# A change to a kernel

A Trainium2 kernel in Tile. Each change is traced through the code before it is run; then its result is given, and at the end why.

## The inputs

From the reference program:

~~~python
D_MODEL = 1024
BATCH = 1
SEQ = 256
DEPTH = 1
CHUNK = 64
N_META = 16
BLOCK = math.gcd(N_META, CHUNK)
N_MIXERS = 2
N_LAYERS_A = (DEPTH + N_MIXERS - 1) // N_MIXERS
N_LAYERS_B = DEPTH // N_MIXERS
EPS = 1e-6
D_FF = 2816
A_HEADS = 8
A_DK = D_MODEL // 2 // A_HEADS
A_DV = D_MODEL // A_HEADS
A_CONV = 4
A_QK = A_HEADS * A_DK
A_V = A_HEADS * A_DV
A_COLS = 2 * A_QK + 2 * A_V + 2 * A_HEADS
B_HEADS = 8
B_DK = 128
B_DV = D_MODEL // B_HEADS
B_F = B_HEADS * B_DK
B_I = B_HEADS * B_DV
B_COLS = 2 * B_F + 2 * B_I
DEPTH_2 = 2
N_A_LAYERS = DEPTH_2 // 2
N_B_LAYERS = DEPTH_2 - N_A_LAYERS
NEG_INF = -1e30
GDN_QK_HEADS = 8
GDN_V_HEADS = 16
GDN_HEAD_DIM = 128
GDN_QK_DIM = GDN_QK_HEADS * GDN_HEAD_DIM
GDN_V_DIM = GDN_V_HEADS * GDN_HEAD_DIM
GDN_CONV_DIM = 2 * GDN_QK_DIM + GDN_V_DIM
GDN_IN_DIM = GDN_CONV_DIM + GDN_V_DIM + 2 * GDN_V_HEADS
GDN_CONV_WIDTH = 4
GDN_CHUNK = 64
SWA_Q_HEADS = 16
SWA_KV_HEADS = 4
SWA_GROUP = SWA_Q_HEADS // SWA_KV_HEADS
SWA_WINDOW = 128
def setup_inputs(seed=0):
    out = dict(first_inputs(seed))
    for name, value in second_inputs(seed + 1).items():
        if name != "x":
            out[name + "_2"] = value
    return out
def setup_inputs(seed=0):
    import zlib
    import numpy as np
    out = dict(_drawn_inputs(seed))
    spreads = {}
    factors = {'a_conv_b': 3.451,
     'a_norm_w_2': 4.205,
     'a_out_norm_w_2': 6.774,
     'kv_norm_w_2': 8.0,
     'b_norm_w_2': 8.0,
     'b_sinks_2': 197.091,
     'ffn_norm_w_2': 4.184,
     'ffn_conv_b_2': 4.063,
     'final_norm_w_2': 22.533,
     'rel_bias_table_2': 3.201}
    for name, (base, spread) in spreads.items():
        noise = np.random.default_rng([zlib.crc32(name.encode()), seed]).standard_normal(out[name].shape)
        drawn = base * np.exp(spread * noise) if base else spread * noise
        out[name] = jnp.asarray(drawn.astype(out[name].dtype))
    for name, factor in factors.items():
        out[name] = (out[name] * factor).astype(out[name].dtype)
    return out
~~~

## The kernel

This version passes the check below. Parts that the changes do not touch are left out, as marked.

~~~python
import math
from contextlib import ExitStack, contextmanager
import numpy as np
import concourse.bass as bass
import concourse.tile as tile
from concourse import mybir
from concourse._compat import with_exitstack
F32 = mybir.dt.float32
F32R = mybir.dt.float32r
I32 = mybir.dt.int32
AF = mybir.ActivationFunctionType
ALU = mybir.AluOpType
# ... lines 13 to 15 left out
D = 1024
KD = 8
NM = 16
SEQ = 256
TT = NM + SEQ
KF = 22
EPS = 1e-6
# ... lines 23 to 30 left out
NCOL = WO_C + 1
# ... lines 32 to 37 left out
class Weave:
# ... lines 39 to 45 left out
    def step(self):
        while self.fillers:
            try:
                r = next(self.fillers[0])
# ... lines 50 to 52 left out
            if r is None:
# ... lines 54 to 57 left out
    def advance(self, c, pool):
        try:
            cost, lat = next(c[1])
# ... lines 61 to 71 left out
    def run(self, conc):
        while self.chains or self.active or self.delayed or self.fillers:
# ... lines 74 to 78 left out
            for pool in (self.delayed, self.active):
                for c in pool:
                    if pick is None and c[0] <= self.now:
                        pick = (c, pool)
            if pick is not None:
# ... lines 84 to 88 left out
def stack_kernel(ctx, tc, w, xt, cols, rows, gw, baw, rel, kc, kb, out, dbg=None, stop=None):
    nc = tc.nc
    V, S, P_, T_ = nc.vector, nc.scalar, nc.gpsimd, nc.tensor
    const = ctx.enter_context(tc.tile_pool(name="const", bufs=1))
    wraw = ctx.enter_context(tc.tile_pool(name="wraw", bufs=4))
    wspl = ctx.enter_context(tc.tile_pool(name="wspl", bufs=5))
    act_p = ctx.enter_context(tc.tile_pool(name="act", bufs=1))
    wk = ctx.enter_context(tc.tile_pool(name="wk", bufs=2))
    sm = ctx.enter_context(tc.tile_pool(name="sm", bufs=2))
    pp = ctx.enter_context(tc.tile_pool(name="pp", bufs=1, space=PSUM))
    rot = [0]
    def ps_mm(tag=None):
        if tag is None:
            rot[0] += 1
            tag = "st" if rot[0] % 3 == 0 else "mm"
        return pp.tile([128, 512], F32, name=tag, tag=tag, bufs=2 if tag == "st" else 4)
    def ps_ax():
# ... lines 106 to 114 stand in the diff
        hi = pool.tile([128, 1024], F32R, name="whi", tag="whi")
# ... lines 116 to 122 stand in the diff
        with tc.tile_pool(name="wx", bufs=3) as pool:
            state["extra"], state["end"] = pool, (first + tiles) // 8
            yield
            state["extra"] = None
    def ahead(hf):
        while state["next"] < NH and state["next"] <= hf:
            load_half(state["next"])
            state["next"] += 1
    def wtile(base, i):
        t = base + i
        hf = t // 8
        ahead(hf + 2)
        hi, lo = state["half"][hf]
        c = (t % 8) * 128
        return hi[:, c:c + 128], lo[:, c:c + 128]
    h = act_p.tile([128, KD, TT], F32, name="h")
    xh = act_p.tile([128, KD, TT], F32R, name="xh")
    xl = act_p.tile([128, KD, TT], F32R, name="xl")
    colt = const.tile([128, NCOL], F32, name="colt")
# ... lines 142 to 150 stand in the diff
    gd_mask = kct[:, K_GD:K_GD + 128]
# ... lines 152 to 158 stand in the diff
        tc.add_manual_dep(then.ins, first.ins.name,
                          mybir.DependencyInfo(mybir.DependencyClass.NoSync, mybir.DependencyReason.DATA),
                          reason="order")
    lastsilu = [None]
    background = []
    def gcol(i, k):
        return colt[:, G_COL + i * 8 + k:G_COL + i * 8 + k + 1]
    def mm3(ps, wt, x, first, last):
        hi, lo = wt
        xhh, xll = x
        T_.matmul(ps, hi, xhh, start=first, stop=False)
        T_.matmul(ps, hi, xll, start=False, stop=False)
        T_.matmul(ps, lo, xhh, start=False, stop=last)
    def proj_m(base, m, kt, rhs, T, tag=None):
        ps = ps_mm(tag)[:, :T]
# ... lines 174 to 180 stand in the diff
            for k in range(kt):
                xhh, xll = rhs(k)
                wts = [wtile(base, j * kt + k) for j in range(group)]
                for j in range(group):
                    T_.matmul(pss[j], wts[j][0], xhh, start=(k == 0), stop=False)
                for j in range(group):
# ... lines 187 to 192 stand in the diff
        for m in range(m, nm):
            evac(m, proj_m(base, m, kt, rhs, T))
    def rsqrt_dve(v, n, pool):
        y = pool.tile([128, n], F32, name="rq_y")
        t = pool.tile([128, n], F32, name="rq_t")
        V.tensor_scalar(out=t.bitcast(I32), in0=v.bitcast(I32), scalar1=1, scalar2=None,
                        op0=ALU.logical_shift_right)
        V.tensor_scalar(out=y.bitcast(I32), in0=t.bitcast(I32), scalar1=-1, scalar2=0x5f3759df,
                        op0=ALU.mult, op1=ALU.add)
        for _ in range(3):
            V.tensor_tensor(out=t, in0=v, in1=y, op=ALU.mult)
            V.tensor_tensor(out=t, in0=t, in1=y, op=ALU.mult)
            V.tensor_scalar(out=t, in0=t, scalar1=-0.5, scalar2=1.5, op0=ALU.mult, op1=ALU.add)
            V.tensor_tensor(out=y, in0=t, in1=y, op=ALU.mult)
        return y
    class Norm:
        def __init__(self, T):
            self.T = T
            self.acc = wk.tile([128, TT], F32, name="acc", tag="acc", bufs=2)
            self.n = 0
        def add(self, src, warm=True):
            a = self.acc[:, :self.T]
            if self.n == 0:
                S.activation(out=a, in_=src, func=AF.Square)
            else:
                sq = wk.tile([128, TT], F32, name="sq", tag="sq", bufs=3)
                S.activation(out=sq[:, :self.T], in_=src, func=AF.Square)
                if self.n < KD - 1:
                    V.tensor_tensor(out=a, in0=a, in1=sq[:, :self.T], op=ALU.add)
                else:
                    self.last = sq
            self.n += 1
# ... lines 225 to 261 stand in the diff
        V.scalar_tensor_tensor(out=xl[:, k, t0:], in0=hk, scalar=gcol(gi, k),
                               in1=xh[:, k, t0:].bitcast(F32), op0=ALU.mult, op1=ALU.subtract)
    def prep_full(k, gi, t0, rb):
        hk = h[:, k, t0:]
        T = TT - t0
        xn = wk.tile([128, TT], F32, name="xn", tag="sq", bufs=3)
        V.scalar_tensor_tensor(out=xn[:, :T], in0=hk, scalar=gcol(gi, k), in1=rb[:, :T],
# ... lines 269 to 274 stand in the diff
        S.copy(dh, src)
        V.tensor_tensor(out=dl, in0=src, in1=dh.bitcast(F32), op=ALU.subtract)
    def done(name):
        if dbg is not None and name in dbg:
            nc.sync.dma_start(out=dbg[name], in_=h)
        return stop == name
    def down(base, kt, rhs, T, t0, post, fin, group=0):
        if post is None:
            def evac(m, ps):
                V.tensor_tensor(out=h[:, m, t0:], in0=ps, in1=h[:, m, t0:], op=ALU.add)
                fin(m)
            proj(base, KD, kt, rhs, T, evac, group)
            return
        gi, half = post
        nrm = Norm(T)
        with tc.tile_pool(name="yg", bufs=1) as yp:
            yg = yp.tile([128, KD, TT], F32, name="yg")
            def evac(m, ps):
# ... lines 293 to 305 stand in the diff
            pend = {}
            def evac(m, ps):
                j = m // 2
                if background and m % 2 == 0:
                    background.pop(0)()
                t = wk.tile([128, TT], F32, name="fu", tag=f"fu{m % 2}", bufs=3 - m % 2)[:, :T]
                if conv is None:
                    V.tensor_tensor(out=t, in0=ps, in1=rb[:, :T], op=ALU.mult)
# ... lines 314 to 319 stand in the diff
                        V.scalar_tensor_tensor(out=t[:, d:], in0=ps[:, :T - d], scalar=wc(2 - d), in1=t[:, d:],
                                               op0=ALU.mult, op1=ALU.add)
                if m % 2 == 0:
                    S.activation(out=t, in_=t, func=AF.Silu)
                    pend[j] = t
                else:
# ... lines 326 to 332 stand in the diff
    for k in range(KD):
        prep(k, 0, 0)
    ahead(0)
    nc.sync.dma_start(out=kct, in_=kc)
    nc.gpsimd.dma_start(out=colt[:, 96:], in_=cols[:, 96:])
# ... lines 338 to 344 stand in the diff
        if m == KD - 1:
            for k in range(KD):
# ... lines 347 to 353 stand in the diff
        a = pool.tile([128, n], F32, name="lg_a")
        V.scalar_tensor_tensor(out=a, in0=x, scalar=-1.0, in1=x, op0=ALU.mult, op1=ALU.max)
        e = pool.tile([128, n], F32, name="lg_e")
        ins = S.activation(out=e, in_=a, func=AF.Exp, scale=-1.0)
        if dep is not None:
            after(dep, ins)
        V.tensor_scalar(out=a, in0=e, scalar1=2.0, scalar2=None, op0=ALU.add)
        V.reciprocal(a, a)
        y = pool.tile([128, n], F32, name="lg_y")
        V.tensor_tensor(out=y, in0=e, in1=a, op=ALU.mult)
        V.tensor_tensor(out=a, in0=y, in1=y, op=ALU.mult)
        V.tensor_scalar(out=e, in0=a, scalar1=1.0 / 17.0, scalar2=None, op0=ALU.mult)
        for d in (15, 13, 11, 9, 7, 5, 3):
            V.scalar_tensor_tensor(out=e, in0=e, scalar=1.0 / d, in1=a, op0=ALU.add, op1=ALU.mult)
        V.scalar_tensor_tensor(out=e, in0=e, scalar=1.0, in1=y, op0=ALU.add, op1=ALU.mult)
        return e
    n2 = Norm(SEQ)
    def fin(m):
        prep(m, 4, NM)
        if m == KD - 1:
            for k in range(KD):
                n2.add(h[:, k, NM:])
    with tc.tile_pool(name="ml", bufs=1) as mp, tc.tile_pool(name="mw", bufs=2) as mq, more_weights(base, 32 * KD):
        qk = mp.tile([128, 8, TT], F32, name="qk")
        va = mp.tile([128, 3, 8, 130], F32, name="va")
        hh = mp.tile([128, 8, SEQ], F32R, name="mhh")
        hl = mp.tile([128, 8, SEQ], F32R, name="mhl")
# ... lines 381 to 386 left out
        def ev_qk(m, ps):
            c = (4, 5, 6, 7, 0, 1, 2, 3)[m]
            zr = wk.tile([128, TT], F32, name="zr", tag="fu0", bufs=3)
            V.tensor_tensor(out=zr, in0=ps, in1=rb, op=ALU.mult)
            wc = lambda tap: colt[:, AC_W + tap * 8 + c:AC_W + tap * 8 + c + 1]
            y = wk.tile([128, TT], F32, name="cy", tag="fu1", bufs=2)
            S.activation(out=y, in_=zr, func=AF.Identity, scale=wc(3), bias=colt[:, AC_B + c:AC_B + c + 1])
            for d in (1, 2, 3):
                V.scalar_tensor_tensor(out=y[:, d:], in0=zr[:, :TT - d], scalar=wc(3 - d), in1=y[:, d:],
                                       op0=ALU.mult, op1=ALU.add)
            lastsilu[0] = S.activation(out=qk[:, c, :], in_=y, func=AF.Silu)
        def ev_v(m, ps):
            vr = wk.tile([128, TT], F32, name="vr", tag="fu0", bufs=3)
            V.tensor_tensor(out=vr, in0=ps, in1=rb, op=ALU.mult)
            pt = ps_ax()
            T_.transpose(pt[:, 0:128], vr[:, NM:NM + 128], ident)
            T_.transpose(pt[:, 128:256], vr[:, NM + 128:], ident)
            T_.transpose(pt[:16, 256:384], vr[:, 0:NM], ident)
            S.copy(va[:, 1:3, m, 0:128], pt[:, 0:256].rearrange("p (a b) -> p a b", a=2))
            S.copy(va[:16, 0, m, 0:128], pt[:16, 256:384])
        proj(base, 4, KD, xrhs(0), TT, ev_v, group=4)
        def vp(m):
            ev_v(m, proj_m(base, vpos[m], KD, xrhs(0), TT))
        def kqp(m):
            ev_qk(m, proj_m(base, kqpos[m], KD, xrhs(0), TT))
# ... lines 412 to 415 left out
        psg = ps_ax()
        for k in range(KD):
            mm3(psg[:16, :TT], (gwh[:, k, :], gwl[:, k, :]), (xh[:, k, :], xl[:, k, :]), k == 0, k == KD - 1)
        gr = mp.tile([16, TT], F32, name="gr")
        V.tensor_tensor(out=gr, in0=psg[:16, :TT], in1=rb[:16, :], op=ALU.mult)
        kqp(0)
        vp(4)
        pgt = ps_ax()
        for i, (o, n) in enumerate(((0, 128), (NM, 128), (NM + 128, 128))):
            T_.transpose(pgt[:, i * 16:i * 16 + 16], gr[:, o:o + n], ident[:16, :16])
        V.tensor_tensor(out=g_sb, in0=pgt[:, 0:48].rearrange("p (a b) -> p a b", a=3),
                        in1=rowt[:, 0:16].unsqueeze(1).to_broadcast([128, 3, 16]), op=ALU.add)
# ... lines 428 to 432 left out
        V.tensor_scalar(out=fx, in0=fx, scalar1=0.0, scalar2=None, op0=ALU.min)
        V.scalar_tensor_tensor(out=lff, in0=lg, scalar=-2.0, in1=fx, op0=ALU.mult, op1=ALU.add)
        kqp(1)
        vp(5)
        psf = ps_ax()
        T_.matmul(psf[:16, 0:8], tri[:16, :16], lf[:16, 0, :], start=True, stop=True)
        T_.matmul(psf[:, 8:16], tri, lf[:, 1, :], start=True, stop=False)
        T_.matmul(psf[:, 8:16], ones[:16, :], lf[:16, 0, :], start=False, stop=True)
        T_.matmul(psf[:, 16:24], tri, lf[:, 2, :], start=True, stop=False)
        T_.matmul(psf[:, 16:24], ones, lf[:, 1, :], start=False, stop=False)
        T_.matmul(psf[:, 16:24], ones[:16, :], lf[:16, 0, :], start=False, stop=True)
# ... lines 444 to 446 left out
        V.scalar_tensor_tensor(out=G_[:16, 0, :], in0=psf[:16, 0:8], scalar=-1.0, in1=g_sb[:16, 0, 0:8],
                               op0=ALU.mult, op1=ALU.add)
        V.scalar_tensor_tensor(out=G_[:, 1:3, :], in0=psf[:, 8:24].rearrange("p (a b) -> p a b", a=2), scalar=-1.0,
                               in1=g_sb[:, 1:3, 0:8], op0=ALU.mult, op1=ALU.add)
        kqp(2)
        vp(6)
        pst = ps_ax()
# ... lines 454 to 456 left out
        gt = mp.tile([8, TT], F32, name="gt")
        V.tensor_copy(gt, pst[:8, :TT])
        mt = mp.tile([8, TT], F32, name="mt")
        V.tensor_tensor_scan(out=mt, data0=gt, data1=gt, initial=0.0, op0=ALU.max, op1=ALU.max)
        kqp(3)
        vp(7)
        psm = ps_ax()
        for i in range(2):
            T_.transpose(psm[:, i * 8:i * 8 + 8], mt[:, NM + i * 128:NM + i * 128 + 128], ident[:8, :8])
# ... lines 466 to 470 left out
        def sc(hd):
# ... lines 472 to 474 left out
            pa = ps_ax()
            for i in range(2):
                T_.matmul(pa[:, i * 128:i * 128 + 128], M_[:, i, hd:hd + 1].to_broadcast([128, 128]), ident,
                          start=True, stop=True)
            T_.matmul(pa[:16, 256:512], kh[:, 0:NM], qh[:, NM:], start=True, stop=True)
            wx = mq.tile([128, 384], F32, name="wx", tag="wx", bufs=3)
            V.scalar_tensor_tensor(out=wx[:, 0:256], in0=pa[:, 0:256], scalar=G_[:, 1, hd:hd + 1],
                                   in1=ml_mask, op0=ALU.subtract, op1=ALU.max)
            V.scalar_tensor_tensor(out=wx[:, 256:384], in0=pa[:, 128:256], scalar=G_[:, 2, hd:hd + 1],
                                   in1=ml_mask[:, 0:128], op0=ALU.subtract, op1=ALU.max)
            exp_after(S.activation(out=wx, in_=wx, func=AF.Exp, scale=-1.0))
            wm = mq.tile([16, 256], F32, name="wm", tag="wm", bufs=3)
            exp_after(S.activation(out=wm, in_=pa[:16, 0:256], func=AF.Exp, scale=-1.0, bias=G_[:16, 0, hd:hd + 1]))
            pq = ps_mm()
            T_.matmul(pq[:, 0:256], kh[:, NM:NM + 128], qh[:, NM:], start=True, stop=True)
            T_.matmul(pq[:, 256:384], kh[:, NM + 128:], qh[:, NM + 128:], start=True, stop=True)
            V.scalar_tensor_tensor(out=wm, in0=pa[:16, 256:512], scalar=0.125, in1=wm, op0=ALU.mult, op1=ALU.mult)
            V.scalar_tensor_tensor(out=wx, in0=pq[:, 0:384], scalar=0.125, in1=wx, op0=ALU.mult, op1=ALU.mult)
            wms[hd], wxs[hd] = wm, wx
        def num(hd):
# ... lines 495 to 502 left out
            dn = sm.tile([128, 2], F32, name="dn", tag="dn")
# ... lines 504 to 506 left out
            V.reciprocal(dn, dn)
            hb = mq.tile([128, 2, 128], F32, name="hb", tag="hb")
            for i in range(2):
                S.activation(out=hb[:, i, :], in_=pnv[:, i, 0:128], func=AF.Copy, scale=dn[:, i:i + 1])
            pns[hd] = hb
        def fin_head(hd):
            hb = pns.pop(hd)
            pt = ps_ax()
# ... lines 515 to 518 left out
            split(hh[:, hd, :], hl[:, hd, :], y)
        def ogp(m):
            ps = proj_m(base, ogpos[m], KD, xrhs(NM), SEQ)
            t = wk.tile([128, TT], F32, name="ot", tag="fu0", bufs=3)
            V.tensor_tensor(out=t[:, :SEQ], in0=ps, in1=rb[:, NM:], op=ALU.mult)
            og = mq.tile([128, SEQ], F32, name="og", tag="og", bufs=6)
            S.activation(out=og, in_=t[:, :SEQ], func=AF.Tanh, scale=0.5)
# ... lines 526 to 530 left out
        V.tensor_tensor(out=em, in0=F_, in1=M_, op=ALU.add)
        exp_after(S.activation(out=em, in_=em, func=AF.Exp, scale=-1.0))
        V.tensor_scalar(out=em, in0=em, scalar1=2.0, scalar2=None, op0=ALU.mult)
        sc(0)
        sc(1)
        for i in range(8):
            num(i)
            if i % 2 == 0 and i < 8:
                ogp(4 + i // 2)
            if i + 2 < 8:
                sc(i + 2)
            if i:
                fin_head(i - 1)
        fin_head(7)
        base += 24 * KD
        down(base, 8, lambda k: (hh[:, k, :], hl[:, k, :]), SEQ, NM, (3, False), fin, group=4)
# ... lines 547 to 553 stand in the diff
    def zero(i, j):
        nc.gpsimd.dma_start(out=xyd[i][:, 2 * j:2 * j + 2, :].rearrange("p a (b c) -> p (a b) c", c=128),
# ... lines 556 to 568 stand in the diff
            return gp.tile([128, SEQ], F32, name="u1k", tag="u1k", bufs=58)
        def unit_r():
            return gp.tile([128, SEQ], F32R, name="u1k", tag="u1k", bufs=58)
        Vn = gp.tile([128, 2, 16, 128], F32, name="Vn")
        bat = unit()
        nc.gpsimd.dma_start(out=bat, in_=baw.rearrange("p a b -> p (a b)"))
        bah, bal = unit_r(), unit_r()
        split(bah, bal, bat)
        bah = bah.rearrange("p (a b) -> p a b", a=KD)
        bal = bal.rearrange("p (a b) -> p a b", a=KD)
        r16 = [gp.tile([128, 4, 128], F32, name=f"R16_{i}") for i in range(2)]
        for r in r16:
# ... lines 581 to 587 stand in the diff
            for d in (1, 2, 3):
                V.scalar_tensor_tensor(out=y[:, d:], in0=ps[:, :SEQ - d], scalar=wc(3 - d), in1=y[:, d:],
                                       op0=ALU.mult, op1=ALU.add)
# ... lines 591 to 597 stand in the diff
            sq = wk.tile([128, TT], F32, name="sq", tag="sq", bufs=3)
            S.activation(out=sq[:, :SEQ], in_=dst, func=AF.Square)
            fill.later(sumsq(m, sq), 4.5)
        def sumsq(m, sq):
            for i in range(2):
                T_.matmul(pss[:, i * 16 + m:i * 16 + m + 1], sq[:, i * 128:i * 128 + 128], ones[:, 0:1],
                          start=True, stop=True)
            fill.mark("q", m)
            yield 0.43, 0.0
        def qkp(m):
            ps = ps_mm()[:, :SEQ]
            for k in range(KD):
                mm3(ps, wtile(base, m * KD + k), xrhs(NM)(k), k == 0, k == KD - 1)
                yield
            ev_qk(m, ps)
        def vp(m):
            ps = ps_mm(None if m < 8 else "st")[:, :SEQ]
            b0 = base + (128 + m * KD if m < 8 else 192 + (2 + m) * KD)
            for k in range(KD):
                mm3(ps, wtile(b0, k), xrhs(NM)(k), k == 0, k == KD - 1)
                yield
            y = conv4(16 + m, ps)
            if m < 8:
                lastsilu[0] = S.activation(out=y, in_=y, func=AF.Silu)
            else:
                t = wk.tile([128, TT], F32, name="vs", tag="fu1", bufs=2)[:, :SEQ]
                S.activation(out=t, in_=y, func=AF.Tanh, scale=0.5)
# ... lines 625 to 628 left out
        def vt(m, y):
            pt = ps_ax()
            for i in range(2):
                T_.transpose(pt[:, i * 128:i * 128 + 128], y[:, i * 128:i * 128 + 128], ident)
            for i in range(2):
                S.activation(out=Vn[:, i, m, :], in_=pt[:, i * 128:i * 128 + 128], func=AF.Copy,
                             scale=(nk if m < 8 else nkh)[:, i, m // 2:m // 2 + 1])
# ... lines 636 to 639 left out
        def gates():
            psb = ps_ax()
            for k in range(KD):
                mm3(psb[:32, :SEQ], (bah[:, k, :], bal[:, k, :]), xrhs(NM)(k), k == 0, k == KD - 1)
            S.copy(bar, psb[:32, :SEQ])
            yield 2.6, 2.0
            pbt = ps_ax()
# ... lines 647 to 666 left out
        def norms():
            psv = pss[:, 0:32].rearrange("p (a b) -> p a b", a=2)
            V.tensor_scalar(out=ssk, in0=psv[:, :, 0:8], scalar1=EPS, scalar2=None, op0=ALU.add)
            V.tensor_scalar(out=nq2, in0=psv[:, :, 8:16], scalar1=EPS, scalar2=4.0 * 128.0 * EPS,
                            op0=ALU.add, op1=ALU.mult)
            sskf = ssk.rearrange("p a b -> p (a b)")
            rk = rsqrt_dve(sskf, 16, gp)
            V.tensor_tensor(out=nk.rearrange("p a b -> p (a b)"), in0=sskf, in1=rk, op=ALU.mult)
            V.tensor_scalar(out=nkh, in0=nk, scalar1=0.5, scalar2=None, op0=ALU.mult)
            V.reciprocal(rk2.rearrange("p a b -> p (a b)"), sskf)
            fill.mark("n")
            yield 0.0, 0.0
        def gates2():
# ... lines 680 to 688 left out
            ex(out=bt, in_=bab[:, :, 0:16], func=AF.Exp, scale=-1.0)
            btf = bt.rearrange("p a b -> p (a b)")
            V.tensor_scalar(out=btf, in0=btf, scalar1=1.0, scalar2=None, op0=ALU.add)
            V.reciprocal(btf, btf)
# ... lines 693 to 698 left out
            pgc = ps_ax()
            for i in range(2):
                T_.matmul(pgc[:, i * 16:i * 16 + 16], tri, gg[:, i, :], start=True, stop=True)
            T_.matmul(pgc[:, 32:48], ones, gg[:, 0, :], start=True, stop=True)
            V.tensor_copy(gc, pgc[:, 0:32].rearrange("p (a b) -> p a b", a=2))
            V.tensor_tensor(out=gx, in0=pgc[:, 32:48], in1=gc[:, 0, :], op=ALU.subtract)
# ... lines 705 to 710 left out
        def zp(m):
            ps = ps_mm("st")[:, :SEQ]
            b0 = base + 192 + (m if m < 10 else m + 8) * KD
            for k in range(KD):
                mm3(ps, wtile(b0, k), xrhs(NM)(k), k == 0, k == KD - 1)
                yield
            t = wk.tile([128, TT], F32, name="zt", tag="fu1", bufs=2)[:, :SEQ]
            S.activation(out=t, in_=ps, func=AF.Tanh, scale=0.5)
# ... lines 719 to 722 left out
        def stage1(q8):
            kt, qt = kT.pop(q8), qT.pop(q8)
            pk = ps_mm("mm")
            T_.matmul(pk[:, 0:256], kt[:, 0:128], kt, start=True, stop=True)
            T_.matmul(pk[:, 256:384], kt[:, 128:256], kt[:, 128:256], start=True, stop=True)
            pq = ps_mm("mm")
            T_.matmul(pq[:, 0:256], kt[:, 0:128], qt, start=True, stop=True)
            T_.matmul(pq[:, 256:384], kt[:, 128:256], qt[:, 128:256], start=True, stop=True)
            U, A[q8], N21[q8] = [unit(), unit()], [unit(), unit(), unit()], unit()
            for j in range(2):
                vh = 2 * q8 + j
                pg = ps_ax()
# ... lines 735 to 738 left out
                for i in range(2):
                    V.scalar_tensor_tensor(out=dc[:, i * 256:i * 256 + 128], in0=pg[:, i * 128:i * 128 + 128],
                                           scalar=gc[:, i, vh:vh + 1], in1=gd_mask, op0=ALU.subtract, op1=ALU.min)
                ex(out=dc[:, 128:256], in_=pg[:, 128:256], func=AF.Exp, bias=gx[:, vh:vh + 1])
# ... lines 743 to 748 left out
                c0 = 4 * (q8 % 4) + 2 * j
                nc.sync.dma_start(out=ud[q8 // 4][:, c0:c0 + 2, :], in_=U[j])
# ... lines 751 to 760 left out
        def invert(hf):
            B = gp.tile([128, 16, 16], F32, name="B", tag="B", bufs=1)
            for a, src in enumerate(diag(ud[hf], 16)):
# ... lines 764 to 775 left out
            S.copy(Y, X.rearrange("p i j -> p j i"))
            for a, dst in enumerate(diag(xyd[hf], 32)):
# ... lines 778 to 780 left out
        def levels(q8):
            u = [unit(), unit()]
            for j in range(2):
                c0 = 4 * (q8 % 4) + 2 * j
                nc.sync.dma_start(out=u[j], in_=ud[q8 // 4][:, c0:c0 + 2, :])
# ... lines 786 to 793 left out
            def us(g, r0, nr, c0, ncl):
                return u[g // 2][r0:r0 + nr, (g % 2) * 128 + c0:(g % 2) * 128 + c0 + ncl]
# ... lines 796 to 820 left out
            for b in (32, 96):
                S.copy(r32[b:b + 32], pr[b:b + 32, 0:128].rearrange("p (g n) -> p g n", g=4))
# ... lines 823 to 840 left out
            S.copy(r64[64:128], pr[64:128, 0:256].rearrange("p (g n) -> p g n", g=4))
# ... lines 842 to 848 left out
        def solve(q8, Y):
# ... lines 850 to 854 left out
            for j in range(2):
                vh = 2 * q8 + j
                T_.matmul(pw[:, j * 128:j * 128 + 128], Y[:, 2 * j], Vn[:, 0, vh, :], start=True, stop=True)
                S.activation(out=pc[:, 2 * j, :], in_=pw[:, j * 128:j * 128 + 128], func=AF.Copy,
                             scale=cc[:, 0, vh:vh + 1])
# ... lines 860 to 864 left out
            V.tensor_tensor(out=Vn[:, 1, 2 * q8:2 * q8 + 2, :], in0=Vn[:, 1, 2 * q8:2 * q8 + 2, :],
                            in1=pw2[:, 0:256].rearrange("p (a b) -> p a b", a=2), op=ALU.subtract)
            yield 0.43, 1.0
            pw3 = ps_mm("mm")
            for j in range(2):
                vh = 2 * q8 + j
                T_.matmul(pw3[:, j * 128:j * 128 + 128], Y[:, 2 * j + 1], Vn[:, 1, vh, :], start=True, stop=True)
                S.activation(out=pc[:, 2 * j + 1, :], in_=pw3[:, j * 128:j * 128 + 128], func=AF.Copy,
                             scale=cc[:, 1, vh:vh + 1])
            yield 0.43, 1.0
            yield from outp(q8, pc)
        def outp(q8, pc):
            aa = A.pop(q8)
            po = ps_mm("mm")
            ss = sm.tile([128, 4], F32, name="ss", tag="ss")
# ... lines 880 to 890 left out
            rv = sm.tile([128, 4], F32, name="rv", tag="rv")
# ... lines 892 to 895 left out
            ro = rsqrt_dve(rv, 4, sm)
            for g in range(4):
                S.activation(out=ob[g], in_=po[:, g * 128:g * 128 + 128], func=AF.Copy, scale=ro[:, g:g + 1])
# ... lines 899 to 902 left out
            for j in range(2):
# ... lines 904 to 906 left out
                V.scalar_tensor_tensor(out=y, in0=pt[:, j * 256:j * 256 + 256], scalar=colt[:, WO_C:WO_C + 1],
# ... lines 908 to 911 left out
            fill.mark("h", q8)
        base_o = base + 48 * KD
        def op_first():
            pss = [ps_mm("st")[:, :SEQ], ps_mm("st")[:, :SEQ], ps_ax()[:, :SEQ], ps_ax()[:, :SEQ]]
            for k in range(16):
                while ("h", k // 2) not in fill.done:
                    yield ("h", k // 2)
                for j in range(4):
                    mm3(pss[j], wtile(base_o, j * 16 + k), (hhs[k], hls[k]), k == 0, k == 15)
                    yield
            for j in range(4):
# ... lines 923 to 930 stand in the diff
                       ([("g",)], front(0)), ([("s", 0)], invert(0)), ([("s", 0)], front(1)),
                       ([("s", 1), ("i", 0)], invert(1))]
        fill.chains += [([("i", q8 // 4)] + ([("h", q8 - 2)] if q8 > 1 else []), levels(q8)) for q8 in range(8)]
        fill.run(4)
        for m in range(4, KD):
            ev_o(m, proj_m(base_o, m, 16, lambda k: (hhs[k], hls[k]), SEQ))
# ... lines 937 to 955 stand in the diff
        nc.gpsimd.dma_start(out=relt, in_=rel)
        kbt = ap_.tile([33, 384], F32, name="kbt")
        nc.gpsimd.dma_start(out=kbt, in_=kb)
        msk = ap_.tile([16, 384], F32, name="msk")
        nc.gpsimd.dma_start(out=msk, in_=bass.AP(tensor=kb.tensor, offset=kb.offset + 32 * 384,
                                                 ap=[[0, 16], [1, 384]]))
        pb = ps_ax()
        T_.matmul(pb[:16, 0:384], relt, kbt[:32, :], start=True, stop=True)
        bv = ap_.tile([16, 384], F32, name="bv")
        V.tensor_tensor(out=bv, in0=pb[:16, 0:384], in1=msk, op=ALU.add)
        dv_ = dr.tile([128, 16, 384], F32, name="dv_")
# ... lines 967 to 973 left out
        hh = ap_.tile([128, 8, SEQ], F32R, name="ahh")
        hl = ap_.tile([128, 8, SEQ], F32R, name="ahl")
        def ev_kv(m, ps):
            if m < 2:
                V.tensor_tensor(out=kk[:, m, :], in0=ps, in1=rb[:, :SEQ], op=ALU.mult)
            else:
                t = wk.tile([128, TT], F32, name="vtt", tag="fu0", bufs=3)[:, :SEQ]
                S.copy(t, ps)
                pt = ps_ax()
                for i in range(2):
                    T_.transpose(pt[:, i * 128:i * 128 + 128], t[:, i * 128:i * 128 + 128], ident)
                for i in range(2):
                    S.activation(out=vt[:, i, (m - 2) * 128:(m - 2) * 128 + 128], in_=pt[:, i * 128:i * 128 + 128],
                                 func=AF.Copy, scale=rt[:, i:i + 1])
        proj(base, 4, KD, xrhs(NM), SEQ, ev_kv, group=4)
        base += 4 * KD
        for k in range(KD):
            prep(k, 8, NM)
        qts, pts = {}, {}
        def qp(m):
            ps = proj_m(base, m, KD, xrhs(NM), SEQ)
            qt = aq.tile([128, SEQ], F32, name="qt", tag="qt", bufs=2)
            V.tensor_tensor(out=qt, in0=ps, in1=rb[:, :SEQ], op=ALU.mult)
# ... lines 997 to 999 left out
        def sco(m):
            qt = qts.pop(m)
            h0 = hq_of(m, 0)
            mx = sm.tile([128, 2, 2], F32, name="mx", tag="mx")
# ... lines 1004 to 1020 left out
            nm = sm.tile([128, 2, 2], F32, name="nm", tag="nm")
            dn = sm.tile([128, 2, 2], F32, name="adn", tag="adn", bufs=3)
            es = sm.tile([128, 2, 2], F32, name="es", tag="es")
            for hf in range(2):
# ... lines 1025 to 1027 left out
                V.tensor_scalar(out=nm[:, hf, :], in0=mx[:, hf, :], scalar1=sk, scalar2=-1.0,
                                op0=ALU.max, op1=ALU.mult)
                S.activation(out=s[:, 0:128], in_=s[:, 0:128], func=AF.Exp, bias=nm[:, hf, 0:1],
                             accum_out=dn[:, hf, 0:1])
                S.activation(out=s[:, 128:384], in_=s[:, 128:384], func=AF.Exp, bias=nm[:, hf, 1:2],
                             accum_out=dn[:, hf, 1:2])
                S.activation(out=es[:, hf, :], in_=nm[:, hf, :], func=AF.Exp, bias=sk)
            V.tensor_tensor(out=dn, in0=dn, in1=es, op=ALU.add)
            V.reciprocal(dn, dn)
            pts[m] = (ss, dn)
        def pv(m):
            ss, dn = pts.pop(m)
            pTs = []
            for hf in range(2):
                pt = ps_ax()
# ... lines 1043 to 1045 left out
                S.copy(pT, pt[:, 0:384])
# ... lines 1047 to 1062 left out
            px = ps_ax()
            for i in range(2):
                T_.transpose(px[:, i * 128:i * 128 + 128], on[:, i * 128:i * 128 + 128], ident)
            S.copy(hh[:, m, :], px[:, 0:256])
            V.tensor_tensor(out=hl[:, m, :], in0=px[:, 0:256], in1=hh[:, m, :].bitcast(F32), op=ALU.subtract)
        qp(0)
        sco(0)
        qp(1)
        sco(1)
        for m in range(8):
            if m + 2 < 8:
                qp(m + 2)
# ... lines 1075 to 1093 stand in the diff
                               op0=ALU.mult, op1=ALU.mult)
        nc.sync.dma_start(out=out[:, k, :], in_=o)
def _tiles(wm, order):
    k, m = wm.shape
    t = wm.reshape(k // 128, 128, m // 128, 128).transpose(2, 0, 1, 3)
    return t[order].reshape(-1, 128, 128)
def _buckets():
    n = np.arange(128)
    nf = np.maximum(n, 1).astype(np.float32)
    large = 16 + (np.log(nf / np.float32(16)) / np.float32(math.log(8.0)) * np.float32(16)).astype(np.int32)
    return np.where(n < 16, n, np.minimum(large, 31))
def layout(inputs):
    f = lambda n: np.asarray(inputs[n])
    x, meta = f("x"), f("meta_tokens")
    xt = np.concatenate([meta, x[0]], 0).T.reshape(8, 128, TT).transpose(1, 0, 2)
    ff = [m for j in range(KF) for m in (j, KF + j)]
# ... lines 1110 to 1113 left out
    gi = f("a_w_in_2")[0]
# ... lines 1115 to 1117 left out
    parts += [_tiles(gi[:, :6144], [*range(8, 16), *range(8), *range(16, 24), *range(32, 42), *range(24, 32), *range(42, 48)]),
              _tiles(f("a_w_out_2")[0], d8)]
    parts += [_tiles(up[0], ff), _tiles(dn[0], d8)]
    hp = [hh for j in range(4) for hh in (j, 4 + j)] + [hh for j in range(4) for hh in (8 + j, 12 + j)]
    wq = f("b_w_q_2")[0].reshape(D, 16, 64)[:, hp].reshape(D, D)
    wo2 = f("b_w_o_2")[0].reshape(16, 64, D)[hp].reshape(D, D)
# ... lines 1124 to 1133 left out
    col = lambda a: a.reshape(-1, 128).T
# ... lines 1135 to 1140 left out
    cols = np.concatenate(cl, 1)
    rows = np.concatenate([f("a_gate_b")[0], f("a_dt_bias_2")[0], f("a_a_log_2")[0], f("b_sinks_2")[0]])[None]
    gw = ai[:, 3072:].reshape(8, 128, 16).transpose(1, 0, 2)
    baw = gi[:, 6144:].reshape(8, 128, 32).transpose(1, 0, 2)
# ... lines 1145 to 1158 left out
    arrs = {"w": w, "xt": xt, "cols": cols, "rows": rows, "gw": gw, "baw": baw, "rel": f("rel_bias_table_2"),
            "kc": kc, "kb": kb}
    return {n: np.ascontiguousarray(a, dtype=a.dtype) for n, a in arrs.items()}
def kernel(**inputs):
# ... lines 1163 to 1171 left out
    with tile.TileContext(nc) as tc:
        stack_kernel(tc, args["w"], args["xt"], args["cols"], args["rows"], args["gw"], args["baw"], args["rel"],
# ... lines 1174 to 1176 left out
    return np.ascontiguousarray(o.transpose(2, 1, 0).reshape(1, SEQ, D))
~~~

## The check

Each version is built for the chip and then run in the instruction-level simulator with its race detector on. The run must end, and the outputs must be finite and agree with the reference within bounds. A version can fail by a data race, a semaphore race, a deadlock, NaN or inf, wrong values, a read of memory that it has not written, or a refusal by the build. The simulator fills memory that was never written with NaN and refuses most reads of bytes that still belong to an earlier tile. Tile gives a tile its slot at its first write; tiles of one tag take their slots in the order in which the code first writes them, while other ready work may be reordered; a deadlock over slots is found when the kernel is built. The race detector takes semaphore waits and drains, with what follows from them, as order. Queue order serves between TensorE's matmuls and transposes, except in the row-tile case below; on another engine it does not order a compute instruction's write after an earlier compute instruction's read, whatever the distance. It also counts as data races, when nothing orders them, two engines on one PSUM bank and 32-partition quadrant, reads included; two matmuls from different row tiles of one tiling mode into one bank and quadrant; and two Pool instructions in which different Q7 cores both read or both write the same 16 partitions, the cores being counted from each operand's start partition. A wait on an engine's compute instruction covers its earlier compute instructions. Most reads of SBUF or PSUM bytes last written under another tensor's name are refused, padding included.

## Change 1, to the kernel above

~~~diff
--- before.py
+++ after.py
@@ -106,9 +106,17 @@
         return pp.tile([128, 512], F32, name="ax", tag="ax", bufs=2)
     state = {"next": 0, "half": {}, "extra": None, "end": 0}
     NH = 2 * w.shape[0]
-    def load_half(u, eng=None):
+    def load_half(u):
         raw = wraw.tile([128, 1024], F32, name="raw", tag="raw")
-        (eng or nc.sync).dma_start(out=raw, in_=w[u // 2, :, (u % 2) * 1024:(u % 2) * 1024 + 1024])
+        c0 = (u % 2) * 1024
+        if u == 0:
+            nc.sync.dma_start(out=raw[:, 0:512], in_=w[0, :, 0:512])
+            nc.sync.dma_start(out=h[:, 2:4, :], in_=xt[:, 2:4, :])
+            nc.sync.dma_start(out=raw[:, 512:], in_=w[0, :, 512:1024])
+            nc.sync.dma_start(out=h[:, 4:6, :], in_=xt[:, 4:6, :])
+            nc.sync.dma_start(out=h[:, 6:8, :], in_=xt[:, 6:8, :])
+        else:
+            nc.sync.dma_start(out=raw, in_=w[u // 2, :, c0:c0 + 1024])
         pool = wspl
         if state["extra"] is not None and u < state["end"] and u % 8 in (1, 4, 7):
             pool = state["extra"]
@@ -116,7 +124,9 @@
         S.copy(hi[:, 0:512], raw[:, 0:512])
         S.copy(hi[:, 512:], raw[:, 512:])
         lo = pool.tile([128, 1024], F32R, name="wlo", tag="wlo")
-        V.tensor_tensor(out=lo, in0=raw, in1=hi.bitcast(F32), op=ALU.subtract)
+        for c in ((0, 512), (512, 1024)) if u == 0 else ((0, 1024),):
+            V.tensor_tensor(out=lo[:, c[0]:c[1]], in0=raw[:, c[0]:c[1]], in1=hi[:, c[0]:c[1]].bitcast(F32),
+                            op=ALU.subtract)
         state["half"][u] = (hi, lo)
     @contextmanager
     def more_weights(first, tiles):
@@ -142,9 +152,7 @@
     kct = const.tile([128, NKC], F32, name="kct")
     rowt = const.tile([128, 64], F32, name="rowt")
     nc.sync.dma_start(out=h[:, 0:2, :], in_=xt[:, 0:2, :])
-    nc.sync.dma_start(out=colt[:, 0:96], in_=cols[:, 0:96])
-    for k in range(2, KD, 2):
-        nc.sync.dma_start(out=h[:, k:k + 2, :], in_=xt[:, k:k + 2, :])
+    nc.scalar.dma_start(out=colt[:, 0:96], in_=cols[:, 0:96])
     ident = kct[:, K_ID:K_ID + 128]
     tri = kct[:, K_TRI:K_TRI + 128]
     ml_mask = kct[:, K_ML:K_ML + 256]
@@ -152,7 +160,8 @@
     ones = const.tile([128, 128], F32, name="ones")
     V.memset(ones, 1.0)
     epsc = const.tile([128, 2], F32, name="epsc")
-    V.memset(epsc, EPS)
+    V.memset(epsc[:, 0:1], EPS)
+    V.memset(epsc[:, 1:2], 4.0 * EPS)
     dm0 = const.tile([128, 1], F32, name="dm0")
     S.activation(out=dm0, in_=epsc[:, 0:1], func=AF.Silu)
     def after(first, then):
@@ -174,7 +183,7 @@
         for k in range(kt):
             mm3(ps, wtile(base, m * kt + k), rhs(k), k == 0, k == kt - 1)
         return ps
-    def proj(base, nm, kt, rhs, T, evac, group=0):
+    def proj(base, nm, kt, rhs, T, evac, group=0, mid=None):
         m = 0
         if group:
             pss = [ps_mm()[:, :T] for _ in range(group)]
@@ -187,6 +196,8 @@
                     T_.matmul(pss[j], wts[j][1], xhh, start=False, stop=False)
                 for j in range(group):
                     T_.matmul(pss[j], wts[j][0], xll, start=False, stop=(k == kt - 1))
+            if mid is not None:
+                mid()
             for j in range(group):
                 evac(j, pss[j])
             m = group
@@ -225,37 +236,45 @@
             if self.n == 4 and warm:
                 d = sm.tile([128, 1], F32, name="dmy", tag="dmy")
                 S.activation(out=d, in_=a[:, 0:1], func=AF.Sqrt)
-        def finish(self, half=False, act=True):
+        def columns(self, act=True):
             T = self.T
             offs = (0, NM, NM + 128) if T == TT else (0, 128)
             n = len(offs)
-            c = 4.0 if half else 1.0
             sd = sm.tile([128, 3], F32, name="sd", tag="sd")
             pa = ps_ax()
             for i, o in enumerate(offs):
                 T_.matmul(pa[:, i:i + 1], self.acc[:, o:o + 128], ones[:, 0:1], start=True, stop=True)
-            V.tensor_scalar(out=sd[:, :n], in0=pa[:, :n], scalar1=c / D, scalar2=c * EPS,
-                            op0=ALU.mult, op1=ALU.add)
+            V.tensor_scalar(out=sd[:, :n], in0=pa[:, :n], scalar1=1.0 / D, scalar2=EPS, op0=ALU.mult, op1=ALU.add)
             ps = ps_ax()
             for i, o in enumerate(offs):
                 T_.matmul(ps[:, i:i + 1], self.last[:, o:o + 128], ones[:, 0:1], start=True, stop=True)
-            V.scalar_tensor_tensor(out=sd[:, :n], in0=ps[:, :n], scalar=c / D, in1=sd[:, :n],
+            V.scalar_tensor_tensor(out=sd[:, :n], in0=ps[:, :n], scalar=1.0 / D, in1=sd[:, :n],
                                    op0=ALU.mult, op1=ALU.add)
-            if act:
-                S.activation(out=sd[:, :n], in_=sd[:, :n], func=AF.Sqrt)
-                rt = sm.tile([128, 3], F32, name="rt", tag="rt", bufs=3)
-                V.reciprocal(rt[:, :n], sd[:, :n])
-            else:
-                rt = rsqrt_dve(sd[:, :n], n, sm)
+            if not act:
+                return rsqrt_dve(sd[:, :n], n, sm)
+            S.activation(out=sd[:, :n], in_=sd[:, :n], func=AF.Sqrt)
+            rt = sm.tile([128, 3], F32, name="rt", tag="rt", bufs=3)
+            V.reciprocal(rt[:, :n], sd[:, :n])
+            return rt
+        def spread(self, rt):
             pb = ps_ax()
-            for i, o in enumerate(offs):
-                wd = NM if (T == TT and i == 0) else 128
+            for i, (o, wd) in enumerate(((0, NM), (NM, 128), (NM + 128, 128))):
                 T_.matmul(pb[:, o:o + wd], rt[:, i:i + 1].to_broadcast([128, 128]), ident[:, :wd],
                           start=True, stop=True)
             rb = wk.tile([128, TT], F32, name="rb", tag="rb", bufs=2)
-            S.copy(rb[:, :T], pb[:, :T])
-            self.pb = pb
-            return rt, rb
+            S.copy(rb, pb[:, :TT])
+            return rb
+        def finish(self, half=False):
+            T = self.T
+            c = 4.0 if half else 1.0
+            ps = ps_ax()[:, :T]
+            T_.matmul(ps, ones, self.acc[:, :T], start=True, stop=False)
+            T_.matmul(ps, ones, self.last[:, :T], start=False, stop=True)
+            sd = wk.tile([128, TT], F32, name="sd", tag="sq", bufs=3)[:, :T]
+            S.activation(out=sd, in_=ps, func=AF.Sqrt, scale=c / D, bias=epsc[:, int(half):int(half) + 1])
+            rb = wk.tile([128, TT], F32, name="rb", tag="rb", bufs=2)
+            V.reciprocal(rb[:, :T], sd)
+            return rb
     def prep(k, gi, t0):
         hk = h[:, k, t0:]
         S.activation(out=xh[:, k, t0:], in_=hk, func=AF.Identity, scale=gcol(gi, k))
@@ -269,6 +288,9 @@
                                op0=ALU.mult, op1=ALU.mult)
         S.copy(xh[:, k, t0:], xn[:, :T])
         V.tensor_tensor(out=xl[:, k, t0:], in0=xn[:, :T], in1=xh[:, k, t0:].bitcast(F32), op=ALU.subtract)
+    def rescale(gi, t0, rb):
+        for k in range(KD):
+            prep_full(k, gi, t0, rb)
     def xrhs(t0):
         return lambda k: (xh[:, k, t0:], xl[:, k, t0:])
     def split(dh, dl, src):
@@ -293,13 +315,13 @@
                 nrm.add(ps)
                 S.activation(out=yg[:, m, :T], in_=ps, func=AF.Identity, scale=gcol(gi, m))
             proj(base, KD, kt, rhs, T, evac, group)
-            _, rb = nrm.finish(half)
+            rb = nrm.finish(half)
             for m in range(KD):
                 t = wk.tile([128, TT], F32, name="t1", tag="t1", bufs=2)
-                V.tensor_tensor(out=t[:, :T], in0=yg[:, m, :T], in1=(nrm.pb if m < 2 else rb)[:, :T], op=ALU.mult)
+                V.tensor_tensor(out=t[:, :T], in0=yg[:, m, :T], in1=rb[:, :T], op=ALU.mult)
                 V.tensor_tensor(out=h[:, m, t0:], in0=h[:, m, t0:], in1=t[:, :T], op=ALU.add)
                 fin(m)
-    def ffn(base, T, t0, rb, conv, post, fin, group=4):
+    def ffn(base, T, t0, rb, conv, post, fin, group=4, gi=None):
         with tc.tile_pool(name="hid", bufs=1) as hp, more_weights(base, 66 * KD):
             hh = hp.tile([128, KF, T], F32R, name="hh")
             hl = hp.tile([128, KF, T], F32R, name="hl")
@@ -314,6 +336,10 @@
                 else:
                     c = j + KF * (m % 2)
                     wc = lambda tap: colt[:, FC_W + conv * 132 + tap * 44 + c:FC_W + conv * 132 + tap * 44 + c + 1]
+                    if m < group:
+                        zr = wk.tile([128, TT], F32, name="zr", tag="sq", bufs=3)[:, :T]
+                        V.tensor_tensor(out=zr, in0=ps, in1=rb[:, :T], op=ALU.mult)
+                        ps = zr
                     S.activation(out=t, in_=ps, func=AF.Identity, scale=wc(2),
                                  bias=colt[:, FC_B + conv * 44 + c:FC_B + conv * 44 + c + 1])
                     for d in (1, 2):
@@ -326,7 +352,7 @@
                     s = pend.pop(j)
                     V.tensor_tensor(out=t, in0=s, in1=t, op=ALU.mult)
                     split(hh[:, j, :], hl[:, j, :], t)
-            proj(base, 2 * KF, KD, xrhs(t0), T, evac, group=group)
+            proj(base, 2 * KF, KD, xrhs(t0), T, evac, group=group, mid=None if gi is None else lambda: rescale(gi, t0, rb))
             down(base + 2 * KF * KD, KF, lambda k: (hh[:, k, :], hl[:, k, :]), T, t0, post, fin)
     base = 0
     n0 = Norm(TT)
@@ -338,7 +364,7 @@
     nc.gpsimd.dma_start(out=rowt, in_=bass.AP(tensor=rows.tensor, offset=rows.offset, ap=[[0, 128], [1, 64]]))
     for k in range(KD):
         n0.add(h[:, k, :], warm=False)
-    _, rb = n0.finish(act=False)
+    rb = n0.spread(n0.columns(act=False))
     n1 = Norm(TT)
     def fin(m):
         prep(m, 2, 0)
@@ -347,7 +373,7 @@
                 n1.add(h[:, k, :])
     ffn(base, TT, 0, rb, None, (1, True), fin, group=0)
     base += 66 * KD
-    rt, rb = n1.finish()
+    rb = n1.finish()
     if done("ffn1"):
         return
     def lnsig(x, n, pool, dep=None):
@@ -547,7 +573,7 @@
         base += 8 * KD
     if done("ml"):
         return
-    _, rb = n2.finish()
+    rb = n2.finish()
     gdr = ctx.enter_context(tc.tile_pool(name="gdr", bufs=1, space=DRAM))
     ud = [gdr.tile([128, 16, 128], F32, name=f"ud{i}") for i in range(2)]
     xyd = [gdr.tile([128, 16, 256], F32, name=f"xyd{i}") for i in range(2)]
@@ -556,13 +582,16 @@
                             in_=ml_mask[:, 128:256].unsqueeze(1).to_broadcast([128, 4, 128]))
     background[:] = [lambda i=i, j=j: zero(i, j) for i in range(2) for j in range(8)]
     n3 = Norm(SEQ)
-    ffn(base, SEQ, NM, rb, None, (5, True), lambda m: n3.add(h[:, m, NM:]))
+    def fin(m):
+        prep(m, 6, NM)
+        if m == KD - 1:
+            for k in range(KD):
+                n3.add(h[:, k, NM:])
+    ffn(base, SEQ, NM, rb, None, (5, True), fin)
     base += 66 * KD
     if done("ffn2"):
         return
-    rt, rb = n3.finish()
-    for k in range(KD):
-        prep_full(k, 6, NM, rb)
+    rb = n3.finish()
     n4 = Norm(SEQ)
     with tc.tile_pool(name="gd", bufs=1) as gp, tc.tile_pool(name="gw", bufs=2) as gq:
         def unit():
@@ -581,7 +610,11 @@
             P_.memset(r, 0.0)
         pss = ps_mm("mm")
         qT, kT = {}, {}
-        def conv4(c, ps):
+        def conv4(c, ps, scaled=True):
+            if not scaled:
+                zr = wk.tile([128, TT], F32, name="zr", tag="sq", bufs=3)[:, :SEQ]
+                V.tensor_tensor(out=zr, in0=ps, in1=rb[:, :SEQ], op=ALU.mult)
+                ps = zr
             wc = lambda tap: colt[:, GC_W + tap * 32 + c:GC_W + tap * 32 + c + 1]
             y = wk.tile([128, TT], F32, name="gy", tag="fu0", bufs=3)[:, :SEQ]
             S.activation(out=y, in_=ps, func=AF.Copy, scale=wc(3))
@@ -591,7 +624,7 @@
             return y
         fill = Weave(pe=0.32)
         def ev_qk(m, ps):
-            y = conv4((m + 8) % 16, ps)
+            y = conv4((m + 8) % 16, ps, m >= 4)
             dst = unit()
             (kT if m < 8 else qT)[m % 8] = dst
             lastsilu[0] = S.activation(out=dst, in_=y, func=AF.Silu)
@@ -923,8 +956,9 @@
                 ev_o(j, pss[j])
         def ev_o(m, ps):
             V.tensor_tensor(out=h[:, m, NM:], in0=ps, in1=h[:, m, NM:], op=ALU.add)
+            prep(m, 9, NM)
             n4.add(h[:, m, NM:])
-        proj(base, 4, KD, xrhs(NM), SEQ, ev_qk, group=4)
+        proj(base, 4, KD, xrhs(NM), SEQ, ev_qk, group=4, mid=lambda: rescale(6, NM, rb))
         fill.fillers = [qkp(m) for m in range(4, 16)] + [vp(m) for m in range(8)] + [zp(m) for m in range(10)]
         fill.fillers += [vp(m) for m in range(8, 16)] + [zp(m) for m in range(10, 16)] + [op_first()]
         fill.chains = [([], gates()), ([("q", m) for m in range(16)], norms()), ([("v7",), ("b",)], gates2()),
@@ -937,19 +971,21 @@
         base += 64 * KD
     if done("gdn"):
         return
-    _, rb = n4.finish()
-    for k in range(KD):
-        prep_full(k, 9, NM, rb)
+    rb = n4.finish()
     n5 = Norm(SEQ)
     def fin(m):
         prep(m, 7, NM)
         n5.add(h[:, m, NM:])
-    ffn(base, SEQ, NM, None, 0, None, fin)
+    ffn(base, SEQ, NM, rb, 0, None, fin, gi=9)
     base += 66 * KD
     if done("ffn3"):
         return
-    rt, rb = n5.finish()
+    rb = n5.finish()
+    rt = n5.columns()
     n6 = Norm(SEQ)
+    def fin(m):
+        prep(m, 10, NM)
+        n6.add(h[:, m, NM:])
     with more_weights(base, 20 * KD), tc.tile_pool(name="at", bufs=1) as ap_, tc.tile_pool(name="aw", bufs=2) as aq, \
             tc.tile_pool(name="dr", bufs=1, space=DRAM) as dr:
         relt = ap_.tile([32, 16], F32, name="relt")
@@ -1075,19 +1111,17 @@
                 sco(m + 2)
             pv(m)
         base += 8 * KD
-        down(base, 8, lambda k: (hh[:, k, :], hl[:, k, :]), SEQ, NM, None, lambda m: n6.add(h[:, m, NM:]), group=4)
+        down(base, 8, lambda k: (hh[:, k, :], hl[:, k, :]), SEQ, NM, None, fin, group=4)
         base += 8 * KD
     if done("attn"):
         return
-    _, rb = n6.finish()
-    for k in range(KD):
-        prep_full(k, 10, NM, rb)
+    rb = n6.finish()
     n7 = Norm(SEQ)
-    ffn(base, SEQ, NM, None, 1, None, lambda m: n7.add(h[:, m, NM:]))
+    ffn(base, SEQ, NM, rb, 1, None, lambda m: n7.add(h[:, m, NM:]), gi=10)
     base += 66 * KD
     if done("ffn4"):
         return
-    _, rb = n7.finish()
+    rb = n7.finish()
     for k in range(KD):
         o = wk.tile([128, TT], F32, name="o", tag="sq", bufs=3)[:, :SEQ]
         V.scalar_tensor_tensor(out=o, in0=h[:, k, NM:], scalar=gcol(11, k), in1=rb[:, :SEQ],
~~~

### Trace

1. The hunks in order.
 - `load_half`: drops `eng`. For u == 0 it splits the `raw` DMA in two and also issues the DMAs of `h[:, 2:4]`, `h[:, 4:6]`, `h[:, 6:8]`. Tag `raw`, tile `h`.
 - `lo`: two half-width subtractions for u == 0. Tag `wlo`.
 - Setup: removes the loop that loaded `h[:, 2:8]`; `colt[:, 0:96]` moves to the ScalarE queue.
 - `epsc`: column 0 EPS, column 1 4·EPS.
 - `proj`: new `mid` callback.
 - `Norm`: `finish` split into `columns`, `spread` and a new `finish` (ones matmul, Sqrt, reciprocal). Tags `sd`, `sq`, `rb`, `rt`, `ax`.
 - `rescale`: eight `prep_full` calls on `xh`/`xl`.
 - `down`: `nrm.pb` replaced by `rb`.
 - `ffn`: `gi`, `zr` on tag `sq` for the first group, `mid`.
 - Callers: n0 uses `spread(columns(act=False))`; n1 to n7 use `finish`; n5 also uses `columns`.
 - GDN: `conv4(..., scaled)`, `ev_qk` with `m >= 4`, `prep(m, 9, NM)` in `ev_o`, `mid` on the first group.
 - `fin` functions with `prep` of 6 and 10.

2. Who now writes `h[:, 2:8, :]`, and when? The setup code after the change holds only `nc.sync.dma_start(out=h[:, 0:2, :], in_=xt[:, 0:2, :])`. The other three slices are written only inside `load_half(0)`, under `if u == 0:`. `load_half` is called in `ahead`: `while state["next"] < NH and state["next"] <= hf: load_half(state["next"])`. So the question is where `ahead` is first called.

3. The callers of `ahead` are `wtile` (`ahead(hf + 2)`) and the direct `ahead(0)`. `wtile` is called from `proj` and `proj_m`, and from GDN generators far later. The first `proj` is inside the first `ffn`, after `n0`. The first call is therefore the direct `ahead(0)`. The code around it is
 `for k in range(KD):`
 `    prep(k, 0, 0)`
 `ahead(0)`
 `nc.sync.dma_start(out=kct, in_=kc)`.
 Do the hunks touch this? The hunk `-326,7 +352,7` ends at old line 332, `n0 = Norm(TT)`. The next is `-338,7 +364,7`. Both have offset 26, so old lines 333 to 337, which are exactly these five, stand unchanged. All eight `prep` calls precede `ahead(0)` in program order.

4. What does `prep` read? `hk = h[:, k, t0:]`, then `S.activation(out=xh[:, k, t0:], in_=hk, func=AF.Identity, scale=gcol(gi, k))`, then `V.scalar_tensor_tensor(out=xl[:, k, t0:], in0=hk, ...)`. By hand with t0 = 0:
 - k = 0 and 1: read `h[:, 0]` and `h[:, 1]`, written by the one DMA traced before. Good.
 - k = 2: reads `h[:, 2, 0:272]`. No instruction traced so far writes it. `h` is a `bufs=1` tile whose slot came with the DMA of slices 0 and 1.
 - k = 7: reads `h[:, 7, 0:272]`, likewise unwritten.
 Then `ahead(0)` traces the writes of `h[:, 2:4]`, `h[:, 4:6]`, `h[:, 6:8]`.

5. Could scheduling put the DMAs first? Dependencies are recorded from the access history as instructions are traced. At the trace of `prep(2, 0, 0)` there is no earlier writer of those bytes, so there is no read-after-write edge. When the DMA of `h[:, 2:4]` is traced, it finds a prior reader and gets a write-after-read edge, so it must wait for the reads. Reordering cannot turn this round, and it is also why the pair is no data race: it is ordered, the wrong way. The reads meet bytes never written. Was anything else written there earlier? `act` is opened near the start and nothing is released before; the bytes hold the fill. Before the change the loop `for k in range(2, KD, 2)` stood ahead of the `prep` loop, so this fault comes from the move alone.

6. The other new DMA, `nc.scalar.dma_start(out=colt[:, 0:96], ...)`, is traced before `prep` reads `gcol(0, k)`. It goes to SBUF from an HWDGE issuer, legal by the Trainium skill's DMA page. Closes, provided `G_COL` lies below 96, which is left out and was needed the same way before.

7. `raw` halves: 512 + 512 cover the tile, and the two `lo` subtractions cover columns 0:512 and 512:1024. Closes.

8. New `finish`: `T_.matmul(ps, ones, self.acc[:, :T], start=True, stop=False)` then `self.last` with stop. The all-ones stationary operand yields the column sum on every partition, at most 272 fp32 columns, in one bank. Sqrt with scale c/D and bias column `int(half)`: for half, sqrt(4·mean + 4·EPS), matching the old c·EPS. `sd` is tag `sq`, `bufs=3`, beside the live `self.last`: two live of three. `rb[:, :T]` is written by reciprocal and read up to T. Closes.

9. `spread` is called once, with T = TT, and loops over 16 + 128 + 128 columns; `rt` from `rsqrt_dve` has n = 3. For n5, `columns` with SEQ gives n = 2, and `ev_kv` reads `rt[:, i:i + 1]` for i in 0, 1. `self.acc` and `self.last` of n5 are still live for that second use: between them only `finish`'s `sd` takes a `sq` slot. Closes.

10. `ffn` with `gi`: the first four outputs are formed from unscaled `xh`, so `zr = ps * rb` restores the norm; `rescale` then rewrites `xh` for the later m, whose `ps` is used directly. Every `mid` write follows the reads of the group's matmuls in trace order, so write-after-read edges exist. The GDN path does the same with `m >= 4`. For `conv is None`, `t = ps * rb` on every m with no rescale, since `gi` is None. Closes.

11. `ev_o` with `prep(m, 9, NM)` overwrites `xh`. `op_first` stands last in `fill.fillers`, and its heads depend on the gates chain, so the readers of the old `xh` are traced before. Closes on the printed lines.

12. Weighing: step 4 is the only fault, and it is certain on every schedule, at the third `prep`, before any projection runs. The read would bring in NaN from the fill, so NaN is its symptom (it would spread through `xh`, `xl` and the first FFN), but the fault met first is the read of `h[:, 2, :]` before any write. Forecast: the version fails by reading memory that was never written, with NaN as the rival description.

Verdict before the run: it reads memory that it has not written, or goes out of bounds (chance of passing: 3 in 100).

### Result

The version read memory that it had not written, or went out of bounds.

~~~text
RuntimeError: Attempt to read data for sbuf tensor h_76 (id: 6) accessed memory that's uninitialized
~~~

## Trying a fix

Step 4 found this fault: the message's `h_76` is tile `h`, whose columns for k = 2 to 7 `prep(k, 0, 0)` reads before `ahead(0)` traces their DMAs. The repair must trace those writes first; calling `ahead(0)` ahead of the loop keeps the new interleaved loading.

~~~diff
--- before.py
+++ after.py
@@ -357,7 +357,7 @@
     base = 0
     n0 = Norm(TT)
+    ahead(0)
     for k in range(KD):
         prep(k, 0, 0)
-    ahead(0)
     nc.sync.dma_start(out=kct, in_=kc)
     nc.gpsimd.dma_start(out=colt[:, 96:], in_=cols[:, 96:])
~~~

With the call moved, every slice of `h` has a traced writer before `prep` and `n0.add` read it, so each read waits for its DMA. The move allocates no extra tile, and `h` exists by then. The remaining risk is a fault hidden behind the first: in the GDN group, `zr` joins tag `sq` while three `sq` tiles await `sumsq` calls that are traced later. The PSUM slots seem to leave room for those calls, so passing is likelier than not. Chance of passing: 82 in 100.

The patched version passed the check.

The pass confirms that tracing the loads of `h[:, 2:8, :]` ahead of the `prep` loop cures the fault; the patched version was not run on a chip. The interleaved loading stays whole. The copies and subtractions of the first weight half are now traced before the `prep` loop. The setup code was another place for the loads. The `sq` risk in the forecast did not show; no run tested that hunk alone.

## Why change 1 failed

The deciding rule has two parts. The check refuses most reads of bytes never written, and Tile takes its dependencies from the order in which the code traces the accesses, so a load traced after a read becomes a write that waits for it. Before the change, the setup loop `for k in range(2, KD, 2)` protected these reads.

A chip would be harmed too (not run): six of the eight blocks of `xh` and `xl` would be computed from leftover SBUF contents, and the first projection would use them.

The trace in hindsight. Steps 3 to 5 decided it, and the passing run bears them out.

Step 2 is false as worded: "The other three slices are written only inside `load_half(0)`". `down` and `ev_o` also write `out=h[:, m, t0:]` or `out=h[:, m, NM:]`, though only after the first `prep` loop, so the finding stands. Step 3 also miscounts: it quotes four lines and calls old lines 333 to 337 "exactly these five"; the fifth is the `colt[:, 96:]` load, which the change leaves alone too.

Step 11 rests partly on left-out lines of `Weave`. The patched version keeps all the lines whose suspicions steps 6 to 11 closed, and its simulator pass found no fault in them. Step 10 left one matter unweighed: in the first GDN group each `zr` takes a slot of tag `sq`, `bufs=3`, beside `sq` tiles whose readers in `sumsq` are traced later. The pass shows no deadlock there.

To carry over. When a change moves an input load into a helper that is called on demand, find that helper's first call and check that every read of the loaded bytes is written after it in the code; Tile keeps a read that comes before the load ahead of it.
